# A change to a kernel

A Trainium2 kernel in Tile. Each change is traced through the code before it is run; then its result is given, and at the end why.

## The inputs

From the reference program:

~~~python
D_MODEL = 1024
BATCH = 1
SEQ = 2048
DEPTH = 1
DEC_BATCH = 1
DEC_SEQ = 2048
PAST_LEN = 128
N_MEM = 256
HEAD_DIM = 64
D_HYENA = 512
D_CONF = 256
D_XATTN = 256
N_XHEADS = D_XATTN // HEAD_DIM
D_MIX = D_HYENA + D_CONF + D_XATTN
SHORT_K = 3
CONF_K = 31
FILT_BANDS = 16
FILT_EMB = 1 + 2 * FILT_BANDS
FILT_HIDDEN = 64
DECAY_TARGET = 1e-2
FAST_DECAY_PCT = 0.3
SLOW_DECAY_PCT = 1.5
EPS = 1e-6
P_HY_U = 3 * D_HYENA
P_HY_G = D_HYENA
P_CF_GLU = 2 * D_CONF
P_CF_G = D_CONF
P_XA_Q = D_XATTN
P_XA_G = D_XATTN
D_IN = P_HY_U + P_HY_G + P_CF_GLU + P_CF_G + P_XA_Q + P_XA_G
SPLITS = (P_HY_U,
          P_HY_U + P_HY_G,
          P_HY_U + P_HY_G + P_CF_GLU,
          P_HY_U + P_HY_G + P_CF_GLU + P_CF_G,
          P_HY_U + P_HY_G + P_CF_GLU + P_CF_G + P_XA_Q)
kernel_name = "hybrid_hyena_conformer_memattn_encoder"
_drawn_inputs = setup_inputs
def setup_inputs(seed: int = 0) -> dict:
    key = jax.random.key(seed)
    ks = iter(jax.random.split(key, 40))
    def nrm(shape, scale):
        return jax.random.normal(next(ks), shape, jnp.float32) * scale
    def gain(shape):
        return 1.0 + nrm(shape, 0.02)
    return {
        "x_prompt": nrm((BATCH, SEQ, D_MODEL), 1.0),
        "x_sample": nrm((DEC_BATCH, DEC_SEQ, D_MODEL), 1.0),
        "mem_prompt": nrm((BATCH, N_MEM, D_MODEL), 1.0),
        "mem_sample": nrm((DEC_BATCH, N_MEM, D_MODEL), 1.0),
        "norm_g": gain((DEPTH, D_MODEL)),
        "mem_norm_g": gain((DEPTH, D_MODEL)),
        "w_in": nrm((DEPTH, D_MODEL, D_IN), D_MODEL ** -0.5),
        "hy_short_w": nrm((DEPTH, SHORT_K, P_HY_U), SHORT_K ** -0.5),
        "hy_short_b": nrm((DEPTH, P_HY_U), 0.01),
        "hy_f_w1": nrm((DEPTH, FILT_EMB, FILT_HIDDEN), FILT_EMB ** -0.5),
        "hy_f_b1": nrm((DEPTH, FILT_HIDDEN), 0.1),
        "hy_f_fr1": 1.0 + nrm((DEPTH, FILT_HIDDEN), 0.05),
        "hy_f_w2": nrm((DEPTH, FILT_HIDDEN, FILT_HIDDEN), FILT_HIDDEN ** -0.5),
        "hy_f_b2": nrm((DEPTH, FILT_HIDDEN), 0.1),
        "hy_f_fr2": 1.0 + nrm((DEPTH, FILT_HIDDEN), 0.05),
        "hy_f_w3": nrm((DEPTH, FILT_HIDDEN, FILT_HIDDEN), FILT_HIDDEN ** -0.5),
        "hy_f_b3": nrm((DEPTH, FILT_HIDDEN), 0.1),
        "hy_f_fr3": 1.0 + nrm((DEPTH, FILT_HIDDEN), 0.05),
        "hy_f_w4": nrm((DEPTH, FILT_HIDDEN, 2 * D_HYENA), 0.03 * FILT_HIDDEN ** -0.5),
        "hy_skip": nrm((DEPTH, D_HYENA), 0.1),
        "cf_dw_w": nrm((DEPTH, CONF_K, D_CONF), CONF_K ** -0.5),
        "cf_dw_b": nrm((DEPTH, D_CONF), 0.01),
        "cf_ln_g": gain((DEPTH, D_CONF)),
        "cf_ln_b": nrm((DEPTH, D_CONF), 0.01),
        "xa_w_kv": nrm((DEPTH, D_MODEL, 2 * D_XATTN), D_MODEL ** -0.5),
        "w_out": nrm((DEPTH, D_MIX, D_MODEL), D_MIX ** -0.5),
        "final_g": gain((D_MODEL,)),
    }
def setup_inputs(seed=0):
    import zlib
    import numpy as np
    out = dict(_drawn_inputs(seed))
    spreads = {}
    factors = {'norm_g': 8.0,
     'mem_norm_g': 64.0,
     'hy_short_b': 25.333,
     'hy_f_b1': 3.551,
     'hy_f_fr1': 8.0,
     'hy_f_fr2': 8.0,
     'hy_f_fr3': 8.0,
     'cf_dw_b': 64.0,
     'cf_ln_g': 64.0,
     'cf_ln_b': 64.0,
     'final_g': 7.837}
    for name, (base, spread) in spreads.items():
        noise = np.random.default_rng([zlib.crc32(name.encode()), seed]).standard_normal(out[name].shape)
        drawn = base * np.exp(spread * noise) if base else spread * noise
        out[name] = __import__('jax').numpy.asarray(drawn.astype(out[name].dtype))
    for name, factor in factors.items():
        out[name] = (out[name] * factor).astype(out[name].dtype)
    return out
~~~

## The kernel

This version passes the check below. Parts that the changes do not touch are left out, as marked.

~~~python
import math
from collections import deque
from contextlib import ExitStack, contextmanager
import numpy as np
import concourse.bass as bass
import concourse.tile as tile
from concourse import mybir
from concourse._compat import with_exitstack
F32 = mybir.dt.float32
F32R = mybir.dt.float32r
BF16 = mybir.dt.bfloat16
AF = mybir.ActivationFunctionType
ALU = mybir.AluOpType
AX = mybir.AxisListType
P = 128
L = 2048
D = 1024
KC = D // P
NB = 4
TB = 512
EPS = 1e-6
CK = 31
CH = CK // 2
MAGIC = 12582912.0
C1, C2, C3 = 6.28125, 0.0019350051879882812, 3.0199159819e-07
PI_SAFE = 3.1415925
COL_X0, COL_X1, COL_V, COL_ZH = 0, 512, 1024, 1536
COL_CV, COL_CG, COL_ZC, COL_Q, COL_ZX = 2048, 2304, 2560, 2816, 3072
def _tables():
# ... lines 30 to 33 left out
    bands = (f32(1e-4) * (f32(1) - step) + f32(15) * step).astype(f32)
    ang = ((f32(2.0 * math.pi / L) * bands)[None, :] * n[:, None]).astype(f32)
    z = np.concatenate([t[:, None], np.cos(ang), -np.sin(ang)], axis=1).astype(f32)
    lo, hi = math.log(1e-2) / 1.5, math.log(1e-2) / 0.3
    s = (np.arange(512, dtype=f32) / f32(511)).astype(f32)
    deltas = np.abs(f32(lo) * (f32(1) - s) + f32(hi) * s).astype(f32)
    n1 = np.arange(64)
    n2 = np.arange(64)
    m = 64 * n1[:, None] + n2[None, :]
    pos = np.where(m < L, m, (2 * L - m) % L)
    zt = np.zeros((66, 64, 32), f32)
# ... lines 45 to 47 left out
    k1 = np.arange(64)
    phi = 2 * np.pi * ((m[:32, :, None] * k1[None, None, :]) % 4096) / 4096
    c, sn = np.cos(phi), np.sin(phi)
    t1 = np.zeros((2, 2, 32, 32, 2, 64))
# ... lines 52 to 56 left out
    ct, st = c.transpose(2, 1, 0) / 4096, sn.transpose(2, 1, 0) / 4096
    t4[0, :, :, 0], t4[1, :, :, 0] = ct, -st
    t4[0, :, :, 1], t4[1, :, :, 1] = st, ct
    kk = np.arange(32)
    ph = 2 * np.pi * ((m[:, :, None] * kk[None, None, :]) % 4096) / 4096
    tf = np.zeros((2, 64, 32, 2, 32))
    for q in range(2):
        tf[q, :, :, 0], tf[q, :, :, 1] = np.cos(ph)[:, q::2], -np.sin(ph)[:, q::2]
        tf[q, :, :, 1, 0] = ((-1.0) ** n1)[:, None]
    psi = 2 * np.pi * ((n2[:, None] * n2[None, :]) % 64) / 64
    cp, sp = np.cos(psi), np.sin(psi)
    def s2(cc, ss):
        return np.block([[cc, -ss], [ss, cc]])
    def s3(cc, ss):
        return np.block([[cc, ss], [-ss, cc]])
    cpr, spr = cp[:, ::-1], sp[:, ::-1]
    kz = s2(cp, sp)
    kz[64:] = 0
    th = 2 * np.pi * n2[:, None] / 128
    kh = np.zeros((128, 128))
    kh[64:, :64] = np.cos(th) * cp - np.sin(th) * sp
    kh[64:, 64:] = -np.cos(th) * sp - np.sin(th) * cp
    fr = (4 * np.arange(16)[:, None, None] + np.arange(2)[None, :, None] + 2 * np.arange(2)).reshape(-1)
    fr = np.concatenate([fr, 64 + fr])
    sf = s2(cp, sp)[fr]
    kz, kh = kz[fr], kh[fr]
    stab = np.stack([s2(cp, sp), s2(cpr, spr), s3(cp.T, sp.T), s3(cpr.T, spr.T), kz, kh, sf], axis=1)
    out = {
        "zt": zt.reshape(66, L), "negt": negt, "delta": np.tile(deltas[None], (128, 1)),
# ... lines 86 to 90 left out
def kernel_body(ctx: ExitStack, tc: tile.TileContext, a: dict):
    nc = tc.nc
    LEAD, PF = 8, 0
    NBT, F5, F2, ML, LP, HB = 6, 2, 3, 0, 1, 4
    PS = bass.MemoryType.PSUM
    xs = (a["x_prompt"], a["x_sample"])
    mems = (a["mem_prompt"], a["mem_sample"])
    outs = (a["y0"], a["y1"])
    dram = ctx.enter_context(tc.tile_pool(name="dram", bufs=1, space=bass.MemoryType.DRAM))
    HD = [[dram.tile([P, L + 2 * CH], F32, name=f"hd{g}{c}") for c in range(2)] for g in range(2)]
    SZ = [[dram.tile([P, L], F32, name=f"sz{g}{c}") for c in range(2)] for g in range(2)]
    QS = [[dram.tile([2, 64, 2, L], F32R, name=f"qs{g}{c}") for c in range(2)] for g in range(2)]
    ZX = [[dram.tile([P, L], F32, name=f"zx{g}{c}") for c in range(2)] for g in range(2)]
    KB = [dram.tile([P, 2048], F32R, name=f"kb{g}") for g in range(2)]
    VT = [dram.tile([P, 512], F32, name=f"vt{g}") for g in range(2)]
    YN = [[dram.tile([P, L], F32, name=f"yn{g}{c}") for c in range(2)] for g in range(2)]
    WS = [dram.tile([26, P, D], F32R, name=f"ws{j}") for j in range(2)]
    UU = dram.tile([4, P, 2 * L], F32, name="uu")
    GG = dram.tile([2, 4, P, L], F32, name="gg")
    XF = dram.tile([16, 257, 512], F32, name="xf")
    X1 = dram.tile([64, 129, 512], F32, name="x1d")
    AA = dram.tile([64, 129, 512], F32, name="aa")
    const = ctx.enter_context(tc.tile_pool(name="const", bufs=1))
    tiny = ctx.enter_context(tc.tile_pool(reuse_waits="tile", name="tiny", bufs=4))
    ident = const.tile([P, P], F32, name="ident")
    va = const.tile([P, 70], F32, name="va")
    vb = const.tile([P, 68], F32, name="vb")
    nc.gpsimd.dma_start(ident, a["ident"])
    nc.gpsimd.dma_start(va, a["va"])
    ones = const.tile([P, P], F32R, name="ones")
    one = const.tile([P, 1], F32, name="one")
    nc.gpsimd.memset(one, 1.0 / 256)
    nc.scalar.copy(ones, one.broadcast_to([P, P]))
    wf = const.tile([P, 384], F32, name="wf")
    dk = const.tile([P, TB + 32], F32, name="dk")
    eps = const.tile([P, 1], F32, name="eps")
    nc.gpsimd.memset(eps, EPS)
    mhalf = const.tile([P, 1], F32, name="mhalf")
    nc.gpsimd.memset(mhalf, -0.5)
    cnt = [0]
    def nm(s):
        cnt[0] += 1
        return f"{s}_{cnt[0]}"
    def psum(c, **tags):
        pools = {t: c.enter_context(tc.tile_pool(reuse_waits="tile", name=nm("ps" + t), bufs=b, space=PS)) for t, b in tags.items()}
        def mk(t):
            return lambda: pools[t].tile([P, TB], F32, tag=t, name=nm(t))
        return [mk(t) for t in tags]
    bgq, fq = deque(), deque()
    pace = {"block": 0, "credit": 0.0, "last": {id(bgq): -1, id(fq): -1}}
    @contextmanager
    def in_order(engines=(nc.tensor, nc.scalar)):
        first = len(nc.cur_bb.bb.instructions)
        yield
        code = list(nc.cur_bb.bb.instructions)
        for e in engines:
            last = next((x for x in reversed(code[:first]) if x.engine == e.engine), None)
            for x in code[first:]:
                if x.engine == e.engine:
                    if last is not None:
                        tc.add_manual_dep(x, last.name, mybir.DependencyInfo(
                            mybir.DependencyClass.NoSync, mybir.DependencyReason.DATA), reason="in_order")
                    last = x
    def background(us):
        pace["block"] += 1
        pace["credit"] = min(pace["credit"], us) + us
        chained = set()
        while pace["credit"] > 0:
            for q in (fq, bgq):
                if not q:
                    continue
                cost, chain, fn = q[0]
                if chain and (id(q) in chained or pace["last"][id(q)] == pace["block"]):
                    continue
                if chain:
                    chained.add(id(q))
                q.popleft()
                with in_order():
                    fn()
                pace["last"][id(q)] = pace["block"]
                pace["credit"] -= cost
                break
            else:
                break
    def drain(q):
        while q:
            q.popleft()[2]()
    def chans(d, g, n):
        return d[g, :, :, n * 64:(n + 2) * 64].rearrange("k c m -> c k m")
    def load_u(q, u, n):
        q.dma_start(u.rearrange("p k i t -> p k (i t)"), UU[:, :, n * P:(n + 2) * P].rearrange("k c t -> c k t"))
    def trans_u(tp, u, i):
        for k in range(4):
            nc.tensor.transpose(tp[:, k * P:(k + 1) * P], u[:, k, i], ident)
    def times_t1(px, th, tl, uh, ul):
        for j, (w, u) in enumerate(((th, uh), (tl, uh), (th, ul))):
            for s in range(2):
                r = slice(64 * s, 64 * s + 64)
                nc.tensor.matmul(px[s], w[r, :], u[r, :], start=j == 0, stop=j == 2)
    def split(hi, lo, src, sub_eng=None):
        nc.scalar.copy(hi, src)
        (sub_eng or nc.gpsimd).tensor_tensor(lo, src, hi.bitcast(F32), op=ALU.subtract)
    def rstd_of(src, junk):
        ss = tiny.tile([P, 1], F32, tag="ss", name=nm("ss"))
        nc.scalar.activation(junk, src, AF.Square, accum_out=ss)
        nc.vector.tensor_scalar(ss, ss, 1.0 / D, EPS, op0=ALU.mult, op1=ALU.add)
        nc.gpsimd.tensor_tensor(ss, ss, mhalf, op=ALU.pow)
        return ss
    with ExitStack() as c1:
        pj, tr, ms = psum(c1, pj=2, tr=2, ms=4)
        xtp = c1.enter_context(tc.tile_pool(reuse_waits="tile", name="xtp", bufs=4))
        bigp = c1.enter_context(tc.tile_pool(reuse_waits="tile", name="bigp", bufs=3))
        wp = c1.enter_context(tc.tile_pool(reuse_waits="tile", name="wp", bufs=4))
        smp = c1.enter_context(tc.tile_pool(reuse_waits="tile", name="smp", bufs=6))
        bgp = c1.enter_context(tc.tile_pool(reuse_waits="tile", name="bgp", bufs=2))
        def big(n=2048, dt=F32):
            return bigp.tile([P, n], dt, tag="big", name=nm("big"))
        def sm(n=TB, dt=F32):
            return smp.tile([P, n], dt, tag="sm", name=nm("sm"))
        def bt(n=TB, dt=F32):
            return bgp.tile([P, n], dt, tag="bg", name=nm("bg"), bufs=NBT)
        def ft(n=TB):
            return bgp.tile([P, n], F32, tag=f"f{n}", name=nm("f"), bufs=F5 if n == TB else F2)
        def cf_background(g):
            def start(st, b, c):
                hb = bt(TB + 2 * CH)
                nc.sync.dma_start(hb, HD[g][c][:, b * TB:b * TB + TB + 2 * CH])
                acc = bt()
                nc.gpsimd.tensor_scalar(acc, hb[:, 0:TB], vb[:, c:c + 1], vb[:, 62 + c:63 + c],
                                        op0=ALU.mult, op1=ALU.add)
                st["h", c], st["a", c], st["q", c] = hb, acc, hb[:, 0:TB]
            def tap(st, c, k):
                nc.vector.scalar_tensor_tensor(
                    st["a", c], st["h", c][:, k:k + TB], vb[:, 2 * k + c:2 * k + c + 1], st["a", c],
                    op0=ALU.mult, op1=ALU.add)
            def total(st, b):
                nc.gpsimd.tensor_tensor(st["q", 0], st["a", 0], st["a", 1], op=ALU.add)
            def mean(st):
                mp = ms()
                nc.tensor.matmul(mp, ones.bitcast(F32), st["q", 0], start=True, stop=True)
                return mp
            def center(st, b):
                mp = mean(st)
                for c in range(2):
                    nc.vector.tensor_tensor(st["a", c], st["a", c], mp, op=ALU.subtract)
            def squares(st, b):
                for c in range(2):
                    nc.scalar.activation(st["q", c], st["a", c], AF.Square)
                nc.gpsimd.tensor_tensor(st["q", 0], st["q", 0], st["q", 1], op=ALU.add)
            def var(st, b):
                vp = mean(st)
                nc.scalar.activation(st["q", 0], vp, AF.Sqrt, bias=eps)
                nc.vector.reciprocal(st["q", 0], st["q", 0])
                for c in range(2):
                    nc.gpsimd.tensor_tensor(st["a", c], st["a", c], st["q", 0], op=ALU.mult)
            def outp(st, b):
                for c in range(2):
                    z, acc = st["q", 1 - c], st["a", c]
                    nc.sync.dma_start(z, SZ[g][c][:, b * TB:(b + 1) * TB])
                    nc.scalar.activation(acc, acc, AF.Silu, bias=vb[:, 66 + c:67 + c], scale=vb[:, 64 + c:65 + c])
                    nc.gpsimd.tensor_tensor(acc, acc, z, op=ALU.mult)
                    nc.sync.dma_start(YN[g][c][:, b * TB:(b + 1) * TB], acc)
            def half(st, b, c):
                yield 0.0, False, lambda: start(st, b, c)
                for k in range(1, CK):
                    yield 0.9, False, lambda k=k: tap(st, c, k)
            sts, chain = [{} for _ in range(NB + 1)], []
            for b in range(NB + 1):
                first = list(half(sts[b], b, 0)) if b < NB else []
                n = -(-len(first) // 8)
                for i in range(8):
                    bgq.extend(chain[i:i + 1])
                    bgq.extend(first[i * n:(i + 1) * n])
                if b < NB:
                    bgq.extend(half(sts[b], b, 1))
                chain = [(us, True, lambda f=f, b=b: f and f(sts[b], b)) for us, f in (
                    (0.0, total), (0.0, None), (1.4, center), (0.0, None), (0.0, squares), (0.0, None), (3.4, var), (0.0, outp))]
        def filter_background():
            fb = big(2048, F32R)
            w4h, w4l, h2h, h2l = (fb[:, i * TB:(i + 1) * TB] for i in range(4))
            def start():
                raw = ft()
                nc.sync.dma_start(raw, a["wf"][:, 384:896])
                split(w4h, w4l, raw)
                nc.sync.dma_start(wf, a["wf"][:, 0:384])
                nc.sync.dma_start(dk[:, 0:TB], a["delta"])
                nc.sync.dma_start(dk[:, TB:TB + 32], a["negt"])
                for t in (h2h, h2l):
                    nc.scalar.activation(t, dk[:, 0:TB], AF.Copy, scale=0.0)
            fw = (wf[0:66, 0:128], wf[:, 128:256], wf[:, 256:384])
            W = 256
            def mlp(st, b, ly):
                if ly == 0:
                    st["h"] = ft(W)
                    nc.sync.dma_start(st["h"][0:66, :], a["zt"][:, b * W:(b + 1) * W])
                h, rows = st["h"], 66 if ly == 0 else P
                ps = ms()
                nc.tensor.matmul(ps[:, 0:W], fw[ly], h[0:rows, :], start=True, stop=True)
                y = ft(W)
                nc.vector.tensor_scalar(y, ps[:, 0:W], va[:, 64 + 2 * ly:65 + 2 * ly], va[:, 65 + 2 * ly:66 + 2 * ly],
# ... lines 291 to 294 left out
                for cst in (C1, C2, C3):
                    nc.vector.scalar_tensor_tensor(y, k, -cst, y, op0=ALU.mult, op1=ALU.add)
                nc.gpsimd.tensor_scalar(y, y, PI_SAFE, -PI_SAFE, op0=ALU.min, op1=ALU.max)
                st["h"] = y
            def sine(st, ly):
                y = st["h"]
                nc.scalar.activation(y, y, AF.Sin)
                if ly == 2:
                    for q in range(2):
                        r = slice(q * 64, (q + 1) * 64)
                        hv = [t.rearrange("p (n j) -> p n j", j=64)[r, :, q * 32:(q + 1) * 32] for t in (h2h, h2l)]
                        split(hv[0], hv[1], y[r, :].rearrange("p (n j) -> p n j", n=8))
            tfs = {}
            def taps(b, n):
# ... lines 309 to 312 left out
                pw, hs = ms(), slice(n * P, (n + 1) * P)
                nc.tensor.matmul(pw, h2h[:, hs], w4h, start=True, stop=False)
                nc.tensor.matmul(pw, h2h[:, hs], w4l, start=False, stop=False)
                nc.tensor.matmul(pw, h2l[:, hs], w4h, start=False, stop=True)
                fl = ft()
                nc.scalar.activation(fl, dk[:, 0:TB], AF.Exp, scale=dk[:, TB + n2p:TB + n2p + 1])
# ... lines 319 to 325 left out
            def spec(b, n):
                n2p = b * 4 + n
                px, f, tf = (ms(), ms()), (tfs.pop(("fl", n2p - 1)), tfs.pop(("fl", n2p))), tfs.pop(n2p // 2)
                for h in range(2):
                    for q in range(2):
                        r, o = slice(64 * q, 64 * q + 64), slice(64 * h, 64 * h + 64)
                        nc.tensor.matmul(px[q][o, :], tf[r, o], f[h][r, :], start=True, stop=True)
                for q in range(2):
                    nc.scalar.copy(f[q], px[q])
                    nc.sync.dma_start(XF[n2p // 2, q * P:(q + 1) * P, :], f[q])
            fq.append((0.0, False, start))
            st = {}
            def step(b, i):
                if b >= 0 and i % 3 < 2:
                    taps(b, i // 3 * 2 + i % 3)
                if b >= 0 and i % 3 == 2:
                    spec(b, i // 3 * 2 + 1)
                if b < 7:
                    (sine if i % 2 else mlp)(st, *((i // 2,) if i % 2 else (b + 1, i // 2)))
            for b in range(-1, 8):
                for i in range(6):
                    us = (0.9 if b >= 0 and i % 3 < 2 else 0.0) + (1.8 if b < 7 and i % 2 == 0 else 0.0)
                    fq.append((us, True, lambda b=b, i=i: step(b, i)))
        xt = {}
        def normed(xb, src, rows_, g0):
            sq, ss = [], tiny.tile([P, 2], F32, tag="ss2", name=nm("ss"))
            acc = tiny.tile([P, 4], F32, tag="ss4", name=nm("acc"))
# ... lines 353 to 362 left out
            for t in range(2):
                dg = sq[0][:, t * P:(t + 1) * P]
                nc.vector.tensor_scalar(dg, ident, ss[:, t:t + 1], None, op0=ALU.mult)
                nc.tensor.matmul(r[:, t * P:(t + 1) * P], ones.bitcast(F32), dg, start=True, stop=True)
            for k in range(KC):
                nc.vector.scalar_tensor_tensor(xb[:, k, :], xb[:, k, :], va[:, g0 + k:g0 + k + 1], r,
                                               op0=ALU.mult, op1=ALU.mult)
        rs1 = const.tile([P, 16], F32, name="rs1")
        def squares_background():
            st = {}
            def rows_in(i):
                st[i] = big().rearrange("p (j d) -> p j d", j=2)
                nc.sync.dma_start(st[i], xs[1][0, i * 256:(i + 1) * 256, :].rearrange("(j p) d -> p j d", p=P))
            def rstd(i):
                t, ss = st.pop(i), rs1[:, 2 * i:2 * i + 2]
                for j in range(2):
                    nc.scalar.activation(t[:, j, :], t[:, j, :], AF.Square, accum_out=ss[:, j:j + 1])
                nc.vector.tensor_scalar(ss, ss, 1.0 / D / 65536, EPS / 65536, op0=ALU.mult, op1=ALU.add)
                nc.gpsimd.tensor_tensor(ss, ss, mhalf.broadcast_to([P, 2]), op=ALU.pow)
            for i in range(8):
                fq.append((0.0, True, lambda i=i: rows_in(i)))
                fq.append((0.2, True, lambda i=i: rstd(i)))
        def normed_known(xb, src, i):
            for k in range(0, KC, 4):
                nc.sync.dma_start(xb[:, k:k + 4, :], src[:, k:k + 4, :])
            dg, r = bt(), ms()[:, 0:256]
            for t in range(2):
                dt = dg[:, t * P:(t + 1) * P]
                nc.vector.tensor_scalar(dt, ident, rs1[:, 2 * i + t:2 * i + t + 1], None, op0=ALU.mult)
                nc.tensor.matmul(r[:, t * P:(t + 1) * P], ones.bitcast(F32), dt, start=True, stop=True)
            for k in range(KC):
                nc.vector.scalar_tensor_tensor(xb[:, k, :], xb[:, k, :], va[:, k:k + 1], r,
                                               op0=ALU.mult, op1=ALU.mult)
        def load_x(g, tb, mid=None):
            xn = []
            for h in range(2):
                if h and mid:
                    mid()
                xn.append(big().rearrange("p (k t) -> p k t", k=KC))
                if g:
                    normed_known(xn[h], a["xt"][g, tb, h], 2 * tb + h)
                else:
                    normed(xn[h], a["xt"][g, tb, h], xs[g][0, tb * TB + h * 256:tb * TB + (h + 1) * 256, :], 0)
            return xn
        def build_xt(tb, xn):
            xh = xtp.tile([P, KC, TB], F32R, tag="xh", name=nm("xh"))
            xl = xtp.tile([P, KC, TB], F32R, tag="xl", name=nm("xl"))
            for h in range(2):
                hs = slice(h * 256, (h + 1) * 256)
                for k in range(0, KC, 4):
                    ks = slice(k, k + 4)
                    nc.scalar.copy(xh[:, ks, hs], xn[h][:, ks, :])
                    (nc.gpsimd if k < LP else nc.vector).tensor_tensor(
                        xl[:, ks, hs], xn[h][:, ks, :], xh[:, ks, hs].bitcast(F32), op=ALU.subtract)
            xt[tb] = (xh, xl)
        def load_w(g, col, first=False):
            r, raws = [], []
            for h in range(2):
                if g == 0:
                    raws.append(sm())
                    nc.sync.dma_start(raws[h], a["win"][col // P, :, h * TB:(h + 1) * TB])
            if not first and g == 0:
                yield
            for h in range(2):
                hs = slice(h * TB, (h + 1) * TB)
                hi = wp.tile([P, TB], F32R, tag="whi", name=nm("whi"))
                lo = wp.tile([P, TB], F32R, tag="wlo", name=nm("wlo"))
                if g == 0:
                    split(hi, lo, raws[h], sub_eng=nc.vector if first and h else None)
                for t, d in ((hi, WS[0]), (lo, WS[1])):
                    t, d = t.bitcast(F32), d[col // P, :, hs].bitcast(F32)
                    nc.sync.dma_start(*((d, t) if g == 0 else (t, d)))
                r.append((hi, lo))
            yield r
        def proj(w, tb, n=TB):
            ps = pj()
            xh, xl = xt[tb]
            for t0 in range(0, TB, n):
                ts_ = slice(t0, t0 + n)
                for k in range(KC):
                    hi, lo = (t[:, (k % 4) * P:(k % 4 + 1) * P] for t in w[k // 4])
                    nc.tensor.matmul(ps[:, ts_], hi, xh[:, k, ts_], start=k == 0, stop=False)
                    nc.tensor.matmul(ps[:, ts_], hi, xl[:, k, ts_], start=False, stop=False)
                    nc.tensor.matmul(ps[:, ts_], lo, xh[:, k, ts_], start=False, stop=k == KC - 1)
            return ps
        LAG = 64
        def hy_conv(st, ps, ch, tb, dst=None):
            pt = sm(578)
            if tb == 0:
                nc.gpsimd.memset(pt[:, 64:65], 0.0)
            else:
                nc.gpsimd.tensor_scalar(pt[:, 0:65], st["p"][:, 512:577], 1.0, 0.0, op0=ALU.mult, op1=ALU.add)
            nc.scalar.copy(pt[:, 65:577], ps)
            if tb == NB - 1:
                nc.gpsimd.memset(pt[:, 577:578], 0.0)
            st["p"] = pt
            o, e = (LAG if tb == 0 else 0), (512 + (LAG if tb == NB - 1 else 0))
            ct = sm(576)
            w = [va[:, 16 + 12 * k + ch:17 + 12 * k + ch] for k in range(3)]
            nc.gpsimd.tensor_scalar(ct[:, o:e], pt[:, o + 1:e + 1], w[1], va[:, 52 + ch:53 + ch],
                                    op0=ALU.mult, op1=ALU.add)
            nc.vector.scalar_tensor_tensor(ct[:, o:e], pt[:, o:e], w[0], ct[:, o:e], op0=ALU.mult, op1=ALU.add)
            out = rows(ct[:, o:e]) if dst is None else scatter(dst, tb * TB - LAG + o, e - o)
            nc.vector.scalar_tensor_tensor(out, rows(pt[:, o + 2:e + 2]), w[2], rows(ct[:, o:e]),
                                           op0=ALU.mult, op1=ALU.add)
            return out, o, e
        def scatter(pm, tok, n):
            return pm.rearrange("p (b a) -> p a b", a=32)[:, tok // 64:(tok + n) // 64, :]
        def rows(ap):
            return ap.rearrange("p (a b) -> p a b", b=64)
        def perm_out(pm, dst, ch, g):
            nc.sync.dma_start(dst[g, ch], pm)
        def gate(u, tb, cv):
            out, o, e = cv
            v = scatter(u, tb * TB - LAG + o, e - o)
            nc.gpsimd.tensor_tensor(v, v, out, op=ALU.mult)
        def hy_u(g, i):
            st = {}
            def x1(tb, ps):
                if tb == 0:
                    st["u"] = big()
                hy_conv(st, ps, 4 + i, tb, st["u"])
            def v(tb, ps):
                gate(st["u"], tb, hy_conv(st, ps, 8 + i, tb))
                if tb == NB - 1:
                    nc.scalar.dma_start(UU[i].rearrange("c (n g t) -> c n g t", g=2, t=32)[:, :, g, :],
                                        st["u"].rearrange("p (n t) -> p n t", t=32))
            return [(COL_X1 + i * P, x1), (COL_V + i * P, v)]
        def hy_g(g, i):
            st = {}
            def z(tb, ps):
                if tb == 0:
                    st["u"] = big()
                nc.scalar.activation(scatter(st["u"], tb * TB, TB), rows(ps), AF.Silu)
            def x0(tb, ps):
                gate(st["u"], tb, hy_conv(st, ps, i, tb))
                if tb == NB - 1:
                    perm_out(st["u"], GG, i, g)
            return [(COL_ZH + i * P, z), (COL_X0 + i * P, x0)]
        def cf(g, i, small):
            st = {}
            def gt(tb, ps):
                if tb == 0:
                    zt = sm(CH)
                    nc.gpsimd.memset(zt, 0.0)
                    nc.sync.dma_start(HD[g][i][:, 0:CH], zt)
                    nc.sync.dma_start(HD[g][i][:, L + CH:L + 2 * CH], zt)
                    if not small:
                        st["s"] = big()
                st[tb] = sm() if small else st["s"][:, tb * TB:(tb + 1) * TB]
                nc.scalar.activation(st[tb], ps, AF.Sigmoid)
            def cv(tb, ps):
                nc.vector.tensor_tensor(st[tb], ps, st[tb], op=ALU.mult)
                if small:
                    nc.sync.dma_start(HD[g][i][:, CH + tb * TB:CH + (tb + 1) * TB], st[tb])
                elif tb % 2:
                    ds_ = slice((tb - 1) * TB, (tb + 1) * TB)
                    nc.sync.dma_start(HD[g][i][:, CH + (tb - 1) * TB:CH + (tb + 1) * TB], st["s"][:, ds_])
            return [(COL_CG + i * P, gt), (COL_CV + i * P, cv)]
        def silu_out(dst, col):
            def f(tb, ps):
                z = sm()
                nc.scalar.activation(z, ps, AF.Silu)
                nc.sync.dma_start(dst[:, tb * TB:(tb + 1) * TB], z)
            return (col, f)
        def xa_q(g, i):
            def f(tb, ps):
                qh, ql = sm(TB, F32R), sm(TB, F32R)
                nc.scalar.activation(qh, ps, AF.Copy, scale=0.125)
                nc.vector.scalar_tensor_tensor(ql, ps, 0.125, qh.bitcast(F32), op0=ALU.mult, op1=ALU.subtract)
                for j, q in enumerate((qh, ql)):
                    for h in range(2):
                        nc.sync.dma_start(QS[g][i][j, :, h, tb * TB:(tb + 1) * TB].bitcast(F32),
                                          q[64 * h:64 * h + 64, :].bitcast(F32))
            return (COL_Q + i * P, f)
        def kv_background():
            st = {}
            def norm(g):
                st["m", g] = big().rearrange("p (k t) -> p k t", k=KC)
                normed(st["m", g], a["mt"][g], mems[g][0], 8)
                st["p", g] = ms(), ms()
            def fetch(k):
                st["r", k] = sm()
                nc.sync.dma_start(st["r", k], a["xa_w_kv"][0, k * P:(k + 1) * P, :])
            def parts(k):
                wh, wl = bt(TB, F32R), bt(TB, F32R)
                split(wh, wl, st["r", k])
                st["w", k] = wh, wl
                for g in range(2):
                    m = sm(TB, F32R)
                    mh, ml = m[:, 0:256], m[:, 256:512]
                    split(mh, ml, st["m", g][:, k, :], sub_eng=nc.vector)
                    st["s", k, g] = mh, ml
            def accum(k):
                wh, wl = st["w", k]
                for g in range(2):
                    mh, ml = st["s", k, g]
                    for s, ps in enumerate(st["p", g]):
                        ss = slice(s * P, (s + 1) * P)
                        for j, (m_, w_) in enumerate(((mh, wh), (mh, wl), (ml, wh))):
                            nc.tensor.matmul(ps, m_[:, ss], w_, start=k == 0 and j == 0, stop=k == KC - 1 and j == 2)
            def store(g):
                kv = bt()
                vt = bt()
                vv = vt.rearrange("p (i m c) -> p i m c", i=2, m=2)
                for s, ps in enumerate(st["p", g]):
                    ss = slice(s * 256, (s + 1) * 256)
                    nc.scalar.copy(kv[:, ss], ps[:, 0:256])
                    nc.vector.tensor_copy(vv[:, :, s, :], ps[:, 256:512].rearrange("p (i c) -> p i c", i=2))
                nc.sync.dma_start(VT[g], vt)
                st["kv", g] = kv
            def keys(g):
                kv, pk = st["kv", g], tr()
                for i in range(2):
                    for s in range(2):
                        nc.tensor.transpose(pk[:, i * 256 + s * P:i * 256 + (s + 1) * P],
                                            kv[:, s * 256 + i * P:s * 256 + (i + 1) * P], ident)
                kt = big(2048, F32R)
# ... lines 581 to 589 left out
                nc.sync.dma_start(KB[g].bitcast(F32), kt.bitcast(F32))
            bgq.append((4.5, True, lambda: norm(0)))
            bgq.append((4.5, True, lambda: (norm(1), fetch(0))))
            for k in range(KC + 1):
                def step(k=k):
                    if k:
                        accum(k - 1)
                    if k < KC:
                        parts(k)
                    if k < KC - 1:
                        fetch(k + 1)
                bgq.append((1.3, True, step))
            bgq.append((2.0, True, lambda: store(0)))
            bgq.append((2.0, True, lambda: (keys(0), store(1))))
            bgq.append((2.0, True, lambda: keys(1)))
        def a_background(n0):
            st = {}
            def load():
                ut = big()
                st["u"] = ut[:, 0:1024].rearrange("p (k i t) -> p k i t", k=4, i=2)
                st["t"] = ut[:, 1024:1280]
                load_u(nc.sync, st["u"], n0)
                nc.sync.dma_start(st["t"].rearrange("p (n c) -> p n c", n=2), a["t1"][:, n0:n0 + 2, :])
            def factors():
                tt = big(512, F32R)
                st["h"], st["l"] = tt[:, 0:256], tt[:, 256:512]
                split(st["h"], st["l"], st["t"])
            def trans(i):
                tp = tr()
                trans_u(tp, st["u"], i)
                st["uh"], st["ul"] = bt(TB, F32R), bt(TB, F32R)
                split(st["uh"], st["ul"], tp, sub_eng=nc.vector)
            def mult(i):
                ss = slice(i * P, (i + 1) * P)
                px = ms(), ms()
                times_t1(px, st["h"][:, ss], st["l"][:, ss], st["uh"], st["ul"])
                for s in range(2):
                    xo = sm()
                    (nc.scalar.copy if s else nc.vector.tensor_copy)(xo, px[s])
                    nc.sync.dma_start(X1[2 * (n0 + i) + s, 0:128, :], xo)
            fq.append((0.0, True, load))
            fq.append((0.7, True, lambda: (factors(), trans(0))))
            fq.append((1.4, True, lambda: (mult(0), trans(1))))
            fq.append((0.7, True, lambda: mult(1)))
        QUEUE = {(0, 0): [kv_background], (0, 7): [squares_background], (0, 4): [lambda: cf_background(0)], (1, 0): [filter_background],
                 (1, 4): [lambda: cf_background(1)],
                 (1, 21): [lambda n=n: a_background(n) for n in range(0, LEAD, 2)]}
        OWN = {COL_X0: 2.2, COL_X1: 2.2, COL_V: 2.2, COL_CV: 0.8, COL_Q: 0.8}
        def own(col):
            base = max(c for c in (COL_X0, COL_X1, COL_V, COL_ZH, COL_CV, COL_CG, COL_ZC, COL_Q, COL_ZX) if c <= col)
            return OWN.get(base, 0.1)
        seq = []
        for g in range(2):
            ch = [cf(g, 0, g == 0)] if g == 0 else [[c] for c in cf(g, 0, False)]
            ch += [[c] for c in cf(g, 1, False)]
            ch += [[silu_out(SZ[g][i], COL_ZC + i * P)] for i in range(2)]
            ch += [[c] for i in range(4) for c in hy_u(g, i)]
            ch += [[c] for i in range(4) for c in hy_g(g, i)]
            xa = [c for i in range(2) for c in (silu_out(ZX[g][i], COL_ZX + i * P), xa_q(g, i))]
            ch += [[xa[0]], [xa[1]], xa[2:4]] if g == 0 else [[c] for c in xa]
            seq += [(g, n, cs) for n, cs in enumerate(ch)]
        ready = {}
        def prefetch(idx):
            if idx < len(seq) and idx not in ready:
                parts = [load_w(seq[idx][0], col, idx == 0) for col, _ in seq[idx][2]]
                ready[idx] = parts, [next(p) for p in parts]
            elif idx in ready and ready[idx][1][0] is None:
                with in_order((nc.scalar,)):
                    ready[idx] = ready[idx][0], [next(p) for p in ready[idx][0]]
        xn = load_x(0, 0, lambda: prefetch(0))
        n = 0
        for idx, (g, n_, cs) in enumerate(seq):
            if n_ == 0:
                n = 0
            if True:
                first, last = idx == 0, g == 0 and (idx + 1 == len(seq) or seq[idx + 1][0] == 1)
                prefetch(idx)
                ws = ready.pop(idx)[1]
                if first:
                    nc.scalar.dma_start(vb, a["vb"])
                    build_xt(0, xn)
                    xn = load_x(0, 1)
                for tb in range(NB):
                    if first and tb > 0:
                        build_xt(tb, xn)
                        xn = load_x(0, tb + 1) if tb < NB - 1 else None
                    for w, (_, f) in zip(ws, cs):
                        f(tb, proj(w, tb, 256 if first and tb < HB else TB))
                    if last:
                        build_xt(tb, xn)
                        xn = load_x(1, tb + 1) if tb < NB - 1 else None
                    else:
                        background(sum(5.4 - own(col) for col, _ in cs))
                    if tb == 2 and not last and g == 0 and idx + 2 < len(seq) and seq[idx + 2][0] == 1:
                        xn = load_x(1, 0)
                    if tb <= PF + 1:
                        prefetch(idx + 1)
                n += len(cs)
                for f in QUEUE.get((g, n - 1 if g else n - 2), ()):
                    f()
        drain(fq)
        drain(bgq)
    wop = ctx.enter_context(tc.tile_pool(reuse_waits="tile", name="wop", bufs=1))
    wo = [[wop.tile([P, D], F32R, name=f"wo{j}{k}") for k in range(KC)] for j in range(2)]
    woh, wol = wo
    ynp = wop.tile([P, 4, 2, L], F32, name="ynp")
    with ExitStack() as c2:
        ms, tr, pa, po_ = psum(c2, ms=2, tr=3, pa=2, po=1)
        sp = c2.enter_context(tc.tile_pool(reuse_waits="tile", name="sp2", bufs=2))
        def tl_(tag, bufs, n=TB, dt=F32):
            return sp.tile([P, n], dt, tag=tag, name=nm(tag), bufs=bufs)
        def t_in():
            return tl_("in", 8)
        def t_out():
            return tl_("o", 5)
        kvs = {}
        def load_kv(g):
            kt, vt = ((woh[0:2], woh[3]), (wol[0:2], wol[2]))[g]
            for i in range(2):
                nc.gpsimd.dma_start(kt[i], KB[g][:, i * 1024:(i + 1) * 1024])
            vt = vt.bitcast(F32)[:, 0:512]
            nc.gpsimd.dma_start(vt, VT[g])
            kvs[g] = ([t.rearrange("p (h q m) -> p h q m", h=2, q=2) for t in kt],
                      vt.rearrange("p (i m c) -> p i m c", i=2, m=2))
        qn = [0]
        def queries(g, i, tb):
            qt = (woh[2], wol[5])[qn[0] % 2]
            qn[0] += 1
            nc.gpsimd.dma_start(qt.rearrange("p (h t) -> p h t", h=2),
                                QS[g][i][:, :, :, tb * TB:(tb + 1) * TB].rearrange("q r h t -> (q r) h t"))
            return qt
# ... lines 721 to 724 left out
        def attention(g, i, tb, qy):
# ... lines 726 to 730 left out
            for u in range(2):
                pt = pts[pn[0] % 6]
                pn[0] += 1
                for t in range(2):
                    sc = ms()
                    for h in range(2):
                        q0 = h * TB + u * 256 + t * P
                        for j in range(2):
                            nc.tensor.matmul(sc[:, h * 256:(h + 1) * 256], qt[:, q0:q0 + P], kb[i][:, h, j, :],
                                             start=j == 0, stop=j == 1)
                    mx = tiny.tile([P, 2], F32, tag="mx", name=nm("mx"))
                    se = tiny.tile([P, 2], F32, tag="se", name=nm("se"))
# ... lines 743 to 752 left out
                    for k in range(4):
                        nc.tensor.transpose(tp[:, k * P:(k + 1) * P], e[:, k * P:(k + 1) * P], ident)
                    tv = tp.rearrange("p (k t) -> p k t", k=4)
                    (nc.vector.tensor_copy if t else nc.scalar.copy)(pt[:, :, t * P:(t + 1) * P], tv)
                for m in range(2):
                    for h in range(2):
                        hs = slice(64 * h, 64 * h + 64)
                        nc.tensor.matmul(o[hs, u * 256:(u + 1) * 256], vt[:, i, m, hs], pt[:, 2 * h + m, :],
                                         start=m == 0, stop=m == 1)
            nc.vector.tensor_tensor(ynp[:, 2 + i, g, tb * TB:(tb + 1) * TB], o, y, op=ALU.mult)
# ... lines 763 to 767 left out
        def a_load(n):
            q = nc.gpsimd if n < LEAD + 2 else nc.sync
            u4 = tl_("u4", 2, 1024).rearrange("p (k i t) -> p k i t", k=4, i=2)
            load_u(q, u4, n)
            t1 = tl_("t1", 2, 256)
            q.dma_start(t1.rearrange("p (n c) -> p n c", n=2), a["t1"][:, n:n + 2, :])
            ua[n // 2] = u4, t1
        def stage_a(n):
# ... lines 776 to 787 left out
            for s in range(2):
                xo = tl_("us", 4)
                (nc.scalar.copy if s else nc.vector.tensor_copy)(xo, px[s])
                nc.scalar.dma_start(X1[2 * n + s, 0:128, :], xo)
        def unit(x, t2, t3, kr, ki, op, out, e2):
            u = tr()
            nc.tensor.matmul(u, stab[:, t2, :], x, start=True, stop=True)
            us = tl_("us", 4)
            nc.scalar.copy(us[0:64, :], u[64:128, :])
            nc.scalar.copy(us[64:128, :], u[0:64, :])
            z = tl_("z", 4)
            nc.vector.tensor_tensor(z, u, kr, op=ALU.mult)
            e2.tensor_tensor(us, us, ki, op=ALU.mult)
            nc.gpsimd.tensor_tensor(z, z, us, op=op)
            o = pa()
            nc.tensor.matmul(o, stab[:, t3, :], z, start=True, stop=True)
            nc.scalar.copy(out, o)
        def spectrum(x, t):
            pk = ms()
            nc.tensor.matmul(pk, stab[:, t, :], x, start=True, stop=True)
            kr, ki = tl_("k0", 3), tl_("k1", 3)
            nc.vector.tensor_copy(kr[0:64, :], pk[0:64, :])
            nc.vector.tensor_copy(kr[64:128, :], pk[0:64, :])
            nc.scalar.activation(ki[0:64, :], pk[64:128, :], AF.Copy, scale=-1.0)
            nc.vector.tensor_copy(ki[64:128, :], pk[64:128, :])
            return kr, ki
        def wo_load(k):
            for h in range(2):
                raw, hs = t_in(), slice(h * TB, (h + 1) * TB)
                nc.sync.dma_start(raw, a["w_out"][0, k * P:(k + 1) * P, hs])
                split(woh[k][:, hs], wol[k][:, hs], raw)
        def fetch(d, k):
            x = t_in()
            for r in range(2):
                if d is XF:
                    src = d[:, 0:256, :].rearrange("n (q r k) c -> n q r k c", q=4, r=2)[:, :, r, k, :]
                else:
                    src = d[:, 64 * r + k, :]
                nc.sync.dma_start(x[64 * r:64 * r + 64, :], src)
            return x
        blocks = [(g, i, tb) for g in range(2) for i in range(2) for tb in range(NB)]
        def more_b(k):
            nonlocal nb
            for _ in range(k):
                if nb < 33:
                    stage_b(nb)
                    nb += 1
        def more_a(k):
            nonlocal na
            for _ in range(k):
                if na < 32:
                    stage_a(na)
                    na += 1
        stab = sp.tile([P, 7, P], F32, name="stab", bufs=1)
        nc.sync.dma_start(stab, a["stab"])
        def stage_b(t):
            xf = fetch(XF, t % 32)
            kr, ki = spectrum(xf, 4 if t == 0 else (5 if t == 32 else 6))
            am = t_out()
            unit(fetch(X1, t), 0, 2, kr, ki, ALU.add, am, nc.vector)
# ... lines 848 to 870 left out
    with ExitStack() as c3:
        ms, tr = psum(c3, ms=4, tr=4)
        sp = c3.enter_context(tc.tile_pool(reuse_waits="tile", name="sp3", bufs=2))
        fg = sp.tile([P, D], F32, name="fg", bufs=1)
        nc.sync.dma_start(fg, a["final_g"].rearrange("(o d) -> o d", o=1).broadcast_to([P, D]))
        ynv = ynp.rearrange("p c g (n1 n2) -> p (c g) n1 n2", n2=64)
        def tokens(x, g, n):
            return x[0, :, :].rearrange("(n1 n2) d -> n1 n2 d", n2=64)[:, 2 * n:2 * n + 2, :]
        g8 = None
        for n in range(32):
            i = n % 2
            if i == 0:
                g8 = sp.tile([P, 4, 2, P], F32, tag="g8", name=nm("g8"))
                for g in range(2):
                    nc.sync.dma_start(g8[:, :, g, :], chans(GG, g, n))
                t4 = sp.tile([P, 4, 64], F32, tag="t4", name=nm("t4"))
                nc.sync.dma_start(t4, a["t4"][:, 2 * n:2 * n + 4, :])
            at = sp.tile([P, 2, TB], F32, tag="at", name=nm("at"), bufs=3)
            for r in range(2):
                nc.sync.dma_start(at[64 * r:64 * r + 64, :, :], AA[:, 64 * r + 2 * n:64 * r + 2 * n + 2, :])
            xr = sp.tile([P, D], F32, tag="xr", name=nm("xr"), bufs=4)
# ... lines 892 to 896 left out
            ys = sp.tile([P, TB], F32, tag="ys", name=nm("ys"))
# ... lines 898 to 901 left out
            mf = sp.tile([P, TB], F32, tag="mf", name=nm("mf"))
# ... lines 903 to 907 left out
            mh = sp.tile([P, 8, P], F32R, tag="mh", name=nm("mh"))
            ml = sp.tile([P, 8, P], F32R, tag="ml", name=nm("ml"))
# ... lines 910 to 921 left out
            junk = sp.tile([P, D], BF16, tag="junk", name=nm("junk"))
# ... lines 923 to 927 left out
    def cols(v):
        return v.reshape(-1, P).T
    def twice(v):
        return np.concatenate([v.reshape(64, 1)] * 2, axis=0)
# ... lines 932 to 945 left out
_INS = ["x_prompt", "x_sample", "mem_prompt", "mem_sample", "hy_skip", "xa_w_kv", "w_out", "final_g"]
def kernel(**inputs):
# ... lines 948 to 951 left out
    for name, v in [(n, inputs[n]) for n in _INS] + list(_tables().items()) + list(_layout(inputs).items()):
        v = np.ascontiguousarray(v)
        arrays[f"in_{name}_dram"] = v
        aps[name] = nc.dram_tensor(f"in_{name}_dram", v.shape, mybir.dt.from_np(v.dtype), kind="ExternalInput").ap()
    for i in range(2):
        aps[f"y{i}"] = nc.dram_tensor(f"out_{i}_dram", (1, L, D), F32, kind="ExternalOutput").ap()
# ... lines 958 to 962 left out
~~~

## The check

Each version is built for the chip and then run in the instruction-level simulator with its race detector on. The run must end, and the outputs must be finite and agree with the reference within bounds. A version can fail by a data race, a semaphore race, a deadlock, NaN or inf, wrong values, a read of memory that it has not written, or a refusal by the build. The simulator fills memory that was never written with NaN and refuses most reads of bytes that still belong to an earlier tile. Tile gives a tile its slot at its first write; tiles of one tag take their slots in the order in which the code first writes them, while other ready work may be reordered; a deadlock over slots is found when the kernel is built. The race detector takes semaphore waits and drains, with what follows from them, as order. Queue order serves between TensorE's matmuls and transposes, except in the row-tile case below; on another engine it does not order a compute instruction's write after an earlier compute instruction's read, whatever the distance. It also counts as data races, when nothing orders them, two engines on one PSUM bank and 32-partition quadrant, reads included; two matmuls from different row tiles of one tiling mode into one bank and quadrant; and two Pool instructions in which different Q7 cores both read or both write the same 16 partitions, the cores being counted from each operand's start partition. A wait on an engine's compute instruction covers its earlier compute instructions. Most reads of SBUF or PSUM bytes last written under another tensor's name are refused, padding included.

## Change 1, to the kernel above

~~~diff
--- before.py
+++ after.py
@@ -153,7 +153,7 @@
                     last = x
     def background(us):
         pace["block"] += 1
-        pace["credit"] = min(pace["credit"], us) + us
+        pace["credit"] = min(pace["credit"], 0.0) + us
         chained = set()
         while pace["credit"] > 0:
             for q in (fq, bgq):
@@ -165,7 +165,7 @@
                 if chain:
                     chained.add(id(q))
                 q.popleft()
-                with in_order():
+                with in_order((nc.tensor, nc.scalar, nc.vector)):
                     fn()
                 pace["last"][id(q)] = pace["block"]
                 pace["credit"] -= cost
@@ -461,11 +461,12 @@
             w = [va[:, 16 + 12 * k + ch:17 + 12 * k + ch] for k in range(3)]
             nc.gpsimd.tensor_scalar(ct[:, o:e], pt[:, o + 1:e + 1], w[1], va[:, 52 + ch:53 + ch],
                                     op0=ALU.mult, op1=ALU.add)
+            yield
             nc.vector.scalar_tensor_tensor(ct[:, o:e], pt[:, o:e], w[0], ct[:, o:e], op0=ALU.mult, op1=ALU.add)
             out = rows(ct[:, o:e]) if dst is None else scatter(dst, tb * TB - LAG + o, e - o)
             nc.vector.scalar_tensor_tensor(out, rows(pt[:, o + 2:e + 2]), w[2], rows(ct[:, o:e]),
                                            op0=ALU.mult, op1=ALU.add)
-            return out, o, e
+            yield out, o, e
         def scatter(pm, tok, n):
             return pm.rearrange("p (b a) -> p a b", a=32)[:, tok // 64:(tok + n) // 64, :]
         def rows(ap):
@@ -481,12 +482,19 @@
             def x1(tb, ps):
                 if tb == 0:
                     st["u"] = big()
-                hy_conv(st, ps, 4 + i, tb, st["u"])
+                cv = hy_conv(st, ps, 4 + i, tb, st["u"])
+                next(cv)
+                return lambda: next(cv)
             def v(tb, ps):
-                gate(st["u"], tb, hy_conv(st, ps, 8 + i, tb))
-                if tb == NB - 1:
+                cv = hy_conv(st, ps, 8 + i, tb)
+                next(cv)
+                def rest():
+                    gate(st["u"], tb, next(cv))
+                    if tb < NB - 1:
+                        return
                     nc.scalar.dma_start(UU[i].rearrange("c (n g t) -> c n g t", g=2, t=32)[:, :, g, :],
                                         st["u"].rearrange("p (n t) -> p n t", t=32))
+                return rest
             return [(COL_X1 + i * P, x1), (COL_V + i * P, v)]
         def hy_g(g, i):
             st = {}
@@ -495,9 +503,13 @@
                     st["u"] = big()
                 nc.scalar.activation(scatter(st["u"], tb * TB, TB), rows(ps), AF.Silu)
             def x0(tb, ps):
-                gate(st["u"], tb, hy_conv(st, ps, i, tb))
-                if tb == NB - 1:
-                    perm_out(st["u"], GG, i, g)
+                cv = hy_conv(st, ps, i, tb)
+                next(cv)
+                def rest():
+                    gate(st["u"], tb, next(cv))
+                    if tb == NB - 1:
+                        perm_out(st["u"], GG, i, g)
+                return rest
             return [(COL_ZH + i * P, z), (COL_X0 + i * P, x0)]
         def cf(g, i, small):
             st = {}
@@ -631,8 +643,8 @@
             fq.append((0.7, True, lambda: (factors(), trans(0))))
             fq.append((1.4, True, lambda: (mult(0), trans(1))))
             fq.append((0.7, True, lambda: mult(1)))
-        QUEUE = {(0, 0): [kv_background], (0, 7): [squares_background], (0, 4): [lambda: cf_background(0)], (1, 0): [filter_background],
-                 (1, 4): [lambda: cf_background(1)],
+        QUEUE = {(0, 0): [kv_background], (0, 7): [squares_background], (0, 4): [lambda: cf_background(0)], (0, 15): [filter_background],
+                 (1, 3): [lambda: cf_background(1)],
                  (1, 21): [lambda n=n: a_background(n) for n in range(0, LEAD, 2)]}
         OWN = {COL_X0: 2.2, COL_X1: 2.2, COL_V: 2.2, COL_CV: 0.8, COL_Q: 0.8}
         def own(col):
@@ -673,13 +685,16 @@
                     if first and tb > 0:
                         build_xt(tb, xn)
                         xn = load_x(0, tb + 1) if tb < NB - 1 else None
-                    for w, (_, f) in zip(ws, cs):
-                        f(tb, proj(w, tb, 256 if first and tb < HB else TB))
+                    later = [f(tb, proj(w, tb, 256 if first and tb < HB else TB)) for w, (_, f) in zip(ws, cs)]
                     if last:
                         build_xt(tb, xn)
                         xn = load_x(1, tb + 1) if tb < NB - 1 else None
                     else:
-                        background(sum(5.4 - own(col) for col, _ in cs))
+                        background(sum(5.0 - own(col) for col, _ in cs))
+                    with in_order((nc.vector,)):
+                        for f in later:
+                            if f:
+                                f()
                     if tb == 2 and not last and g == 0 and idx + 2 < len(seq) and seq[idx + 2][0] == 1:
                         xn = load_x(1, 0)
                     if tb <= PF + 1:
~~~

### Trace

1. The hunks, in order.
 - `background`: credit kept over becomes `min(credit, 0.0)`. Only debt carries; a surplus is dropped.
 - `in_order` for background closures gains `nc.vector`.
 - `hy_conv` becomes a generator that yields after the Pool `tensor_scalar` into `ct` and again with its result (tag `sm`, 6 slots).
 - `x1`, `v` and `x0` call `next(cv)` once and return a closure for the rest (tags `sm` and `big`, `UU`, `GG`).
 - `QUEUE`: `filter_background` moves from (1,0) to (0,15); `cf_background(1)` moves from (1,4) to (1,3).
 - Main loop: block pay falls from 5.4 to 5.0 minus `own`, and the returned closures run after `background`, under `in_order((nc.vector,))`.

2. Generator semantics. `x1` calls `next(cv)` (Pool part), then the later closure calls `next(cv)` (two vector ops, yields the triple). `gate` unpacks `next(cv)` as `out, o, e`. `z`, `gt` and `silu_out` return None, which `if f:` skips. `cv` is a local of each call, so nothing is shared between trips. `st["p"] = pt` is set before the first yield, so the next trip still finds it. This closes.

3. `sm` slots. `pt` and `ct` are now live across `background`. Which background items take `sm` during hy columns? Only `kv_background` and `a_background`. `kv_background` has 14 chain items (2 norms, 9 steps, 3 stores/keys), one per block, over idx 1 to 4 (16 blocks), so it ends before idx 5. `a_background` is queued only after n=22 of g=1, past the hy columns. cf and filter use tags `bg`, `f512`, `f256`. No `sm` trouble.

4. `cf_background(1)` at (1,3). It runs after n=4, the column that writes `HD[1][1]`; `HD[1][0]` is written earlier. `outp` reads `SZ[1][c]`, written at n=5 and 6. Could `outp(0)` be traced first? It follows 60 taps at 0.9 (54) plus most of another half, over 15 blocks at about 4.9, while the SZ columns take 8. It comes after; closed.

5. `filter_background` at (0,15): `fb` holds one of three `big` slots from idx 16. hy_g holds one more, and `load_x(1, 0)` at idx 22 takes two after the last `perm_out` was traced at idx 20. `squares_background` starts after idx 7 with 16 items, one a block, so it is done at idx 11 and `rs1` is complete. `big` fits.

6. Tag `bg` has `NBT` = 6 slots. `cf_background` holds `hb` and `acc` for c=0 and c=1 of block b until `outp(b)`, and block b+1's c=0 pair starts before `outp(b)`: 4 + 2 = 6. `normed_known` takes `dg = bt()` from the same tag. Is `cf_background(0)` in its six-tile window when `load_x(1, 0)` is traced? That call comes at idx 22, tb 2, since g=0 has 24 entries (idx 0 to 23) and `seq[24][0] == 1`. The pacing has to be run by hand.

7. Rules: a chain item needs that its queue has popped nothing in this block (`pace["last"][id(q)] == pace["block"]`); otherwise the other queue is tried, and when neither can pop, the loop breaks and the surplus is dropped. Block 1 is idx 5, tb 0. Pay: X1/V/X0 2.8, ZH and ZX 4.9, Q 4.2.
 - b=0: 60 taps with no chain finish in block 20, with fq squares taking 0.2 in every second block from 14 on. The 1.2 left is dropped.
 - b=1: `total` and `start` in block 21, `center` 24, `squares` 28, `var` 31, `outp(0)` 34 (idx 13). Its c=1 half ends in block 41.
 - b=2: `total`, `start` in block 42, `center` 44. After idx 15 fq holds the filter: `start` in block 45, then one step a block, costing 1.8, 0, 1.8, 0, 1.8, 0 for b=-1 and 2.7, 0.9, 1.8, 0.9, 2.7, 0 after that.
 - `var(1)` runs in block 50 and `outp(1)` in 52. The c=1 half of b=2 starts in block 53; 28 taps are left after it, 25 after 56, 9 after 60, 3 after 64, and 0 in 65. Blocks 45 and 63 land on a credit of about 0.0; taking either one tap more or less meets again by blocks 49 and 64.

8. On to idx 21 and 22.
 - Block 66: `total(2)`, `start(3,0)`, 3 taps. From here six `bg` tiles are live.
 - Block 67: the None item and 4 taps. Block 68: `center(2)` and 1 tap. Block 69: 3 taps.
 - Block 70 (idx 22, tb 1): None and 2 taps. Block 71 (tb 2): 2 taps, then `squares(2)` is barred.
 Then `load_x(1, 0)` is traced. `squares(2)`, `var(2)` and `outp(2)` are still in the queue.

9. Does any of the six slots come free without `dg`? The four tiles of b=2 are all used again in `outp(2)`: `z` is `st["q", 1 - c]` and `acc` is `st["a", c]`. The pair of b=3 still has taps to come. `dg` is written after those six by tag order, so it waits for one of them.

10. Where does `outp(2)` get traced? Block 72 (idx 22, tb 3) has 4.2 - 1.8 = 2.4: `squares(2)` and three taps, no `outp`. idx 23 is `last` and calls no `background`. `var(2)` and `outp(2)` thus fall in g=1. `var` opens with `mean`, a TensorE matmul that `in_order` places after the last traced tensor instruction, a `proj` matmul of g=1 or something chained behind one. That `proj` reads `xt[tb]` from `build_xt`, which reads `xn`, multiplied by `r`, the matmul of `ones` with `dg`. So `dg` waits for `outp(2)`, `outp(2)` for `var(2)`, `var(2)` for `proj`, and `proj` for `dg`. The new vector chain puts the taps of b=3 behind g=1 work as well.

11. Why did the passing code escape? With 5.4 and carried surplus, idx 5 to 20 pay 32·3.2 + 16·5.3 + 16·3.2 = 238.4 against cf's 216 + 19.2 = 235.2, with no filter yet taking a share. The cf queue was about empty before idx 22. The constants agree.

12. Left-out lines: `taps`, `mlp` and `normed` are partly unseen, but their costs are printed in the `fq.append` and `bgq.append` calls, and `normed_known` is printed whole. The finding does not rest on hidden lines.

13. Weighing: the split `hy_conv`, the `sm` and `big` tags and the SZ order all hold. The pacing leaves six `bg` tiles open when `dg` needs a seventh, and the cycle exists on every schedule. The forecast is a deadlock over slots, found at build.

Verdict before the run: it deadlocks (chance of passing: 5 in 100).

### Result

The version deadlocked.

~~~text
DeadlockException: Deadlock detected!
Tile bg_633_4929 (needed by I-4931, InstTensorScalarPtr from kernel.py::391) is waiting for a slot of tag 'bg' of pool 'bgp' (bufs=6); all of that tag's slots are held by bg_425_3443, bg_426_3445, bg_485_3945, bg_486_3947, bg_583_4633, bg_584_4635.
Tile big_652_5090 (needed by I-5091, InstDMACopy from kernel.py::387) is waiting for a slot of tag 'big' of pool 'bigp' (bufs=3); all of that tag's slots are held by big_434_3526, big_632_4926, big_635_4943.
Tile whi_724_5641 (needed by I-5643, InstDMACopy from kernel.py::434) is waiting for a slot of tag 'whi' of pool 'wp' (bufs=4); all of that tag's slots are held by whi_658_5124, whi_660_5128, whi_701_5455, whi_703_5459.
Tile wlo_725_5642 (needed by I-5644, InstDMACopy from kernel.py::434) is waiting for a slot of tag 'wlo' of pool 'wp' (bufs=4); all of that tag's slots are held by wlo_659_5125, wlo_661_5129, wlo_702_5456, wlo_704_5460.
If the tiles on a line above must be live at the same time, raise bufs= for their tag or give some of them another tag.
  line 973, in kernel: with tile.TileContext(nc, schedule_with_timeline_sim=True) as tc:
~~~

## Trying a fix

Steps 9 and 10 found this fault: `bg_633` is `dg`, and the six `bg` holders, from `bg_425` to `bg_584`, are the open cf tiles. The `big`, `whi` and `wlo` lines follow from it. `a_background` asks for `bg` slots by the same unchecked pacing, so both borrow `sm`.

~~~diff
--- before.py
+++ after.py
@@ -386,5 +386,5 @@
             for k in range(0, KC, 4):
                 nc.sync.dma_start(xb[:, k:k + 4, :], src[:, k:k + 4, :])
-            dg, r = bt(), ms()[:, 0:256]
+            dg, r = sm(), ms()[:, 0:256]
             for t in range(2):
                 dt = dg[:, t * P:(t + 1) * P]
@@ -630,5 +630,5 @@
                 tp = tr()
                 trans_u(tp, st["u"], i)
-                st["uh"], st["ul"] = bt(TB, F32R), bt(TB, F32R)
+                st["uh"], st["ul"] = sm(TB, F32R), sm(TB, F32R)
                 split(st["uh"], st["ul"], tp, sub_eng=nc.vector)
             def mult(i):
~~~

At `load_x(1, 0)` every `sm` tile already has its last use traced, the four raws of idx 23 included, so `dg` waits only for earlier work. After n=21 no `hy_conv` tile is live; `uh` and `ul` leave four of six slots for outputs. No pool grows. The remaining risks are an ordering fault in the new vector chains, or a slot count that the deadlock hid. Both look small beside the recounted tags. Chance of passing: 82 in 100.

The patched version passed the check.

The run confirms that the two `sm` edits together cure the fault, with no deadlock, race or wrong value left in the simulator (the patched version was not run on a chip). It does not show that the `uh`/`ul` edit was needed, as no run tested it alone. Change 1 stays whole. What is given up is room in `sm`: `dg`, `uh` and `ul` now share six slots with the foreground outputs.

## Why change 1 failed

The deciding rule is that tiles of one tag are first written in code order and a tile's first write waits for a slot, so the uses that must end before a slot comes free must not themselves wait for work that needs the tile. Before the change, the pay of 5.4, the carried surplus and the filter queued only at (1, 0) brought `outp(2)` ahead of `load_x(1, 0)`. The patched version leaves the late `outp(2)` and frees `dg` from it.

On a chip. The build stops while the instructions are being ordered, so no program exists and nothing reaches a chip.

The trace in hindsight. The forecast of a deadlock was right, and by the true cause. Step 8 decided it: `squares(2)`, `var(2)` and `outp(2)` are still queued when `load_x(1, 0)` is traced. Steps 9 and 10 turn that into the cycle, and the passing run, which leaves the pacing alone, bears them out. Step 3's finding that `sm` has room also holds with the tiles that the patch adds.

Step 4 is false in "over 15 blocks at about 4.9": only the eight blocks of the two SZ columns pay 4.9, and the hy_u columns after them pay 2.8. Its conclusion stands, since 8 · 4.9 = 39.2 is less than the 54 of block 0's taps.

Step 7's doubt about a credit near 0.0 in blocks 45 and 63 made no difference to the outcome. Step 12 is right that the pacing needs no left-out line.

To carry over. When a change alters the pay, carry-over or queue position of paced background work, run the blocks forward to each foreground allocation of the shared tag. Check that the closures that release its slots are traced before that allocation or, if they come later, that no data dependence, slot or engine chain puts them behind work that depends on it.
